# A change to a kernel

A Trainium2 kernel in raw Bass. Each change is traced through the code before it is run; then its result is given, and at the end why.

## The inputs

From the reference program:

~~~python
D_MODEL = 1024
BATCH = 1
SEQ = 512
DEPTH = 2
HEAD_DIM = 64
N_HEADS_A = D_MODEL // HEAD_DIM
WIDTH_A = N_HEADS_A * HEAD_DIM
N_Q_HEADS_B = D_MODEL // HEAD_DIM
N_KV_HEADS_B = 4
GROUP_B = N_Q_HEADS_B // N_KV_HEADS_B
WIDTH_B = N_Q_HEADS_B * HEAD_DIM
KV_WIDTH_B = N_KV_HEADS_B * HEAD_DIM
WINDOW = 128
Q_BLOCK = 128
ROT_DIM = HEAD_DIM // 4
ROPE_THETA = 500000.0
EPS = 1e-6
N_A_LAYERS = DEPTH // 2
N_B_LAYERS = DEPTH - N_A_LAYERS
DEPTH_2 = 1
D_MIX = D_MODEL
HG_HEADS = 4
HG_DK = 128
HG_DV = 128
HG_WIDTH = HG_HEADS * HG_DV
HG_CHUNK = 64
SA_HEADS = 4
SA_HEAD_DIM = 64
SA_WIDTH = SA_HEADS * SA_HEAD_DIM
IDX_HEADS = 8
IDX_DIM = 32
IDX_TOPK_MAX = 256
IDX_TOPK_DIV = 4
CV_WIDTH = D_MIX - HG_WIDTH - SA_WIDTH
CV_WIDTH_FILTER = 31
D_FF = 4 * D_MODEL
N_MOD = 6
NEG_BIG = -1e30
TINY = 1e-30
D_IN = sum(IN_SIZES)
_drawn_inputs = setup_inputs
def setup_inputs(seed=0):
    out = dict(first_inputs(seed))
    for name, value in second_inputs(seed + 1).items():
        if name != "x":
            out[name + "_2"] = value
    return out
def setup_inputs(seed=0):
    import zlib
    import numpy as np
    out = dict(_drawn_inputs(seed))
    spreads = {}
    factors = {'norm_a_g': 7.429,
     'b_forget': 4.405,
     'qnorm_a_g': 8.0,
     'knorm_a_g': 8.0,
     'kv_norm_g': 8.0,
     'knorm_b_g': 8.0,
     'norm_b_g': 8.0,
     'qnorm_b_g': 8.0,
     'sinks': 64.0,
     'norm_mix_w_2': 31.368,
     'hg_onorm_w_2': 64.0,
     'cv_b_2': 200.0,
     'cv_ln_w_2': 200.0,
     'cv_ln_b_2': 200.0,
     'ada_b_2': 7.212,
     'norm_mlp_w_2': 8.0,
     'cv_w_2': 12.502,
     'mlp_w1_2': 7.846,
     'mlp_w2_2': 7.245}
    for name, (base, spread) in spreads.items():
        noise = np.random.default_rng([zlib.crc32(name.encode()), seed]).standard_normal(out[name].shape)
        drawn = base * np.exp(spread * noise) if base else spread * noise
        out[name] = __import__('jax').numpy.asarray(drawn.astype(out[name].dtype))
    for name, factor in factors.items():
        out[name] = (out[name] * factor).astype(out[name].dtype)
    return out
~~~

## The kernel

This version passes the check below. Parts that the changes do not touch are left out, as marked.

~~~python
import math
import numpy as np
import concourse.bass as bass
from concourse import mybir
from contextlib import ExitStack
D = 1024
SEQ = 512
P = 128
KT = D // P
NQ = SEQ // P
DH = 64
WIDTH_A = 1024
EPS = 1e-6
SLOTS = 4
AHEAD = 3
# ... lines 16 to 21 left out
VEC = {}
# ... lines 23 to 30 left out
TURN_PARTS = [6.28125, _second, TWO_PI - 6.28125 - _second]
PI_DOWN = 3.1415925
# ... lines 33 to 42 stand in the diff
        self.slot = (base + j) % SLOTS
        self.of_slot = i * (per // SLOTS) + (base + j) // SLOTS
        self.of_pair = i * (per // 2) + (base + j) // 2
        self.bank = (base + j) % 2
        self.of_bank = i * (per // 2) + (base + j) // 2
# ... lines 48 to 55 left out
def wait(eng, sem, value):
    if not isinstance(value, int) or value > 0:
        eng.wait_ge(sem, value)
# ... lines 59 to 75 left out
        self.eng, self.sem, self.base, self.here, self.i, self.per = eng, sem, 0, 0, 0, 0
# ... lines 77 to 81 left out
def repeated(eng, turns, body, link=None, first=0):
# ... lines 83 to 101 left out
def build(nc, a, out):
# ... lines 103 to 106 left out
    with ctx:
        def sb(name, shape, dt=f32):
            return ctx.enter_context(nc.sbuf_tensor(name, shape, dt))
        sems = {}
        def sem(name):
            counter, base = AFTER.get(name, (name, 0))
            if counter not in sems:
                sems[counter] = ctx.enter_context(nc.semaphore(counter))
            return sems[counter]
        def since(name):
            return AFTER.get(name, (name, 0))[1]
# ... lines 118 to 125 left out
        ident = sb("ident", [P, P])
# ... lines 127 to 139 left out
        cs = sb("cs", [P, 2, SEQ])
        cosb, sinb = cs[:, 0, :], cs[:, 1, :]
        scr = sb("scr", [P, 4096])
# ... lines 143 to 148 left out
        tmp = sb("tmp", [P, 2, SEQ])
        qraw, kraw, vraw = sb("qraw", [P, SEQ]), sb("kraw", [P, SEQ]), sb("vraw", [P, SEQ])
        zraw, th = sb("zraw", [P, SEQ]), sb("th", [P, SEQ])
# ... lines 152 to 155 left out
        og = sb("og", [P, SEQ])
# ... lines 157 to 177 left out
        LOW, ASUM, ASHARE, AFREE = range(4)
        sa = sb("sa", [P, 2, 4, 2, NQ])
        TOP, NEGM, SUM, SINKE, TOTAL, SHARE = range(6)
        bs = sb("bs", [P, 2, 6, 2, NQ])
        MEAN, SQUARE, ROOT, MINUS = range(4)
# ... lines 183 to 185 left out
        sqT, skT, svT = cbias, kd[:, 0:2, :], [vraw[:, :], zraw[:, :]]
        svp = vb[:, :, :, :].rearrange("p a b c -> p (a b c)").rearrange("p (q d) -> p q d", q=NQ)
        ca, cb, cth2 = [rms[:, 1, :], rinv[:, 1, :]], tmp, sq
        TAPS = 30
        cx = scr[:, 3072:4096].rearrange("p (c s) -> p c s", c=2)
# ... lines 191 to 200 stand in the diff
        state = scr[:, 1024:1408].rearrange("p (c k) -> p c k", c=3)
# ... lines 202 to 206 left out
        S = [ctx.enter_context(nc.psum_tensor(f"S{n}", [P, SEQ], f32)) for n in range(2)]
        T = [ctx.enter_context(nc.psum_tensor(f"T{n}", [P, SEQ], f32)) for n in range(2)]
        O = ctx.enter_context(nc.psum_tensor("O", [P, SEQ], f32))
        N = ctx.enter_context(nc.psum_tensor("N", [P, SEQ], f32))
        w_here = [sem(f"w_here{n}") for n in range(2)]
        w_hi, w_lo, gemm_done = sem("w_hi"), sem("w_lo"), sem("gemm_done")
        UA, UOA, UKV, UB, UOB, UI, UH, UOM, UM = 1, 33, 41, 45, 61, 69, 82, 98, 106
# ... lines 214 to 216 left out
        A_ROUND = [[(3, 0, 4 * P)], [(2, 0, 3 * P)], [(1, 0, 2 * P), (0, 2 * P, P)]]
        A_BLOCKS = [[(3, 0), (3, 1), (3, 2), (3, 3)], [(2, 0), (2, 1), (2, 2)], [(1, 0), (1, 1), (0, 0)]]
# ... lines 219 to 228 left out
        KE, QE, LV0 = 0, 1, 2
# ... lines 230 to 264 left out
            sp.wait_ge(sem("a_o"), 24)
# ... lines 266 to 311 left out
        def _(pool):
            g = nc.gpsimd
            link = Link(pool, sem("pool_link"))
            def split_lo(u):
                pool.wait_ge(w_hi, u.n + 1)
                wait(pool, gemm_done, u.n - (SLOTS - 1))
                g.tensor_tensor(wL[:, u.slot], w32[:, u.slot % 2], wH[:, u.slot].bitcast(f32),
                                ALU.subtract).then_inc(w_lo, 1)
            def split_next(u):
                if u.n + AHEAD < NU:
                    split_lo(Unit(u.n + AHEAD))
# ... lines 323 to 336 left out
            for n in range(2):
                pool.wait_ge(sem("cg_softplus"), n + 1)
                link(g.tensor_scalar(cx[:, n, :], cb[:, n, :], 0.0, None, ALU.min))
                g.tensor_tensor(cth2[:, n, :], cx[:, n, :], cth2[:, n, :], ALU.subtract).then_inc(sem("cg_logsig"), 1)
            pool.wait_ge(sem("cg_sigmoid"), 2)
            for k in range(2):
                g.tensor_tensor(cx[:, k, :], ca[k], cth2[:, k, :], ALU.mult).then_inc(sem("conv_in"), 1)
            def add_terms(first, last_):
                for n in range(first, last_):
                    pool.wait_ge(sem("conv_term"), n + 3)
                    wait(pool, sem("conv_added"), n - 1)
# ... lines 348 to 369 stand in the diff
                split_lo(Unit(UH + AHEAD, j))
            for n in range(8):
                split_next(Unit(UOM, n))
# ... lines 373 to 377 left out
        mm = nc.tensor.matmul
        v, s = nc.vector, nc.scalar
        def rsqrt_scalar(link, which, scale, taken, done, mean=None):
            mean = rms[:, which, :] if mean is None else mean
            link(s.activation(rinv[:, which, :], N[:, :], ACT.Ln, bias=epsc[:, 0:1], scale=scale))
            s.activation(mean, N[:, :], ACT.Identity, bias=epsc[:, 0:1], scale=scale).then_inc(taken, 1)
            link(s.activation(rinv[:, which, :], rinv[:, which, :], ACT.Exp, scale=-0.5))
            s.activation(sq[:, which, :], rinv[:, which, :], ACT.Square).then_inc(done, 1)
        def rsqrt_vector(link, which, mean=None, root=None):
# ... lines 387 to 395 left out
        def square(act, key, k, x_ready, before=0):
# ... lines 397 to 402 left out
        def norm_high(act, key, tiles=range(KT)):
            _, _, shift, H, L = NORMS[key]
            for k in tiles:
                act.wait_ge(sem(f"h32_{key}"), k + 1 + since(f"h32_{key}"))
                bias = 0.0 if shift is None else modT[:, shift + k:shift + k + 1]
# ... lines 408 to 458 left out
        FIRST, SECOND = range(KT // 2), range(KT // 2, KT)
        def silu_scalar_1(act, link, ph, n, z, th):
            link(s.activation(th, z, ACT.Abs))
            link(s.activation(th, th, ACT.Exp, scale=-1.0))
            s.activation(th, th, ACT.Ln, bias=1.0).then_inc(sem(f"{ph}_softplus"), 1)
# ... lines 464 to 467 left out
        def silu_scalar_2(act, ph, n, th):
            act.wait_ge(sem(f"{ph}_logsig"), n + 1 + since(f"{ph}_logsig"))
            s.activation(th, th, ACT.Exp).then_inc(sem(f"{ph}_sigmoid"), 1)
# ... lines 471 to 533 left out
            wait(pe, sem("a_logits"), 8 * n + 2 * r)
# ... lines 535 to 541 left out
                last.then_inc(sem("a_scores"), 1)
# ... lines 543 to 547 left out
                dve.wait_ge(sem("a_scores"), 2 * turn + h + 1)
                wait(dve, sem("a_pT"), 2 * turn - 3 + h)
# ... lines 550 to 553 left out
                                           accum_out=sa[:, n % 2, LOW, h, q:q + 1]).then_inc(sem("a_logits"), 1)
# ... lines 555 to 561 left out
                    act.wait_ge(sem("a_logits"), done)
                    part = slot[:, h * 512 + at:h * 512 + at + w]
                    s.activation(part, part, ACT.Exp, bias=sa[:, n % 2, LOW, h, q:q + 1], scale=-1.0,
                                 accum_out=sa[:, n % 2, ASUM, h, q:q + 1]).then_inc(sem("a_exps"), 1)
# ... lines 566 to 569 left out
                pe.wait_ge(sem("a_exps"), 8 * n + 2 * r + (h + 1) * len(A_ROUND[r]))
                wait(pe, sem("a_pT_out"), 2 * turn + h - 1)
# ... lines 572 to 576 left out
                last.then_inc(sem("a_pT"), 1)
        def take_turned_a(act, n, r):
            turn = 3 * n + r
            slot = ringT[:, turn % 2 * 1024:turn % 2 * 1024 + 1024]
            w = len(A_BLOCKS[r]) * P
            for h in range(2):
                act.wait_ge(sem("a_pT"), 2 * turn + h + 1)
                wait(act, sem("a_o"), turn - 1)
                s.activation(slot[:, h * 512:h * 512 + w], T[h][:, 0:w], ACT.Copy).then_inc(sem("a_pT_out"), 1)
        def mix_a(pe, n, r):
            turn = 3 * n + r
            slot = ringT[:, turn % 2 * 1024:turn % 2 * 1024 + 1024]
            if r == 0:
                wait(pe, sem("a_gated"), n)
            pe.wait_ge(sem("a_pT_out"), 2 * turn + 2)
# ... lines 592 to 595 left out
            last.then_inc(sem("a_o"), 1)
        def shares_a(dve, n):
            dve.wait_ge(sem("a_exps"), 8 * n + 8)
            v.reciprocal(sa[:, n % 2, ASHARE], sa[:, n % 2, ASUM]).then_inc(sem("a_share"), 1)
        wide_a = tmp[:, 0, :]
        def widen_a(act, n):
            act.wait_ge(sem("a_share"), n + 1)
            wait(act, sem("a_spread"), n)
            s.activation(wide_a.rearrange("p (q h d) -> p q h d", q=NQ, h=2),
                         sa[:, n % 2, ASHARE].rearrange("p h q -> p q h").unsqueeze(3).broadcast_to((P, NQ, 2, DH)), ACT.Copy
                         ).then_inc(sem("a_wide"), 1)
        def spread_a(pe, n):
            pe.wait_ge(sem("a_wide"), n + 1)
# ... lines 609 to 611 left out
            last.then_inc(sem("a_spread"), 1)
        def gate_a(dve, link, n):
            dve.wait_ge(sem("a_silu"), n + 1)
            wait(dve, sem("a_gated_lo"), n)
            dve.wait_ge(sem("a_o"), 3 * n + 3)
            link(v.tensor_tensor(og[:, :], O[:, :], sg[:, :], ALU.mult))
            dve.wait_ge(sem("a_spread"), n + 1)
            v.tensor_tensor(og[:, :], og[:, :], N[:, :], ALU.mult).then_inc(sem("a_gated"), 1)
        def take_v(act, m):
            u = unit_a(m, 2)
# ... lines 622 to 710 stand in the diff
        def low_c(dve, t):
            dve.wait_ge(sem("a_gated_hi"), 9 + t)
            v.tensor_tensor(lo1[:, 4 + t, :], og[:, :], hi1[:, 4 + t, :].bitcast(f32), ALU.subtract).then_inc(sem("a_gated_lo"), 1)
        def take_az(act, link, n):
# ... lines 715 to 717 left out
            s.activation(zraw[:, :], G[u.bank][:, :], ACT.Copy).then_inc(sem("a_zraw"), 1)
# ... lines 719 to 752 left out
        def exps_b(act, n, r):
            st = bs[:, n % 2]
            act.wait_ge(sem("b_negmax"), 2 * n + r + 1)
            for h in range(2):
                wait(act, sem("b_pT"), 4 * n + 2 * r + h - 1)
                for q, at, w in B_ROUND[r]:
                    s.activation(pb[:, h * 512 + at:h * 512 + at + w], S[h][:, at:at + w], ACT.Exp,
                                 bias=st[:, NEGM, h, q:q + 1], scale=bq[:, n % 2, ROOT, h, q:q + 1],
# ... lines 761 to 876 left out
        def _(pe):
# ... lines 878 to 886 left out
                wait(pe, sem("a_pT_out"), 6 * m - 1)
# ... lines 888 to 1033 left out
            def index_scores(first, last_):
                for n in range(first, last_):
                    q, lo = 1 + n // 8, 32 * (n % 4)
                    wait(pe, sem("i_acc"), n - 3)
                    mm(index_bank(n)[:, 0:(q + 1) * P], iqT[lo:lo + 32, n % 8 // 4, q * P:(q + 1) * P],
                       ik4[lo:lo + 32, 0:(q + 1) * P], start=True, stop=True, tile_position=(lo, 0)).then_inc(sem("i_scores"), 1)
            def gemm_i(n, part=range(KT)):
                gemm(pe, Unit(UI, n), hi2, lo2, mark("i_raw", n - 1), part=part)
            gemm_i(3)
            pe.wait_ge(sem("i_raw"), 3)
            for q in range(NQ):
                last = nc.tensor.transpose(T[0][:, q * P:(q + 1) * P], vraw[:, q * P:(q + 1) * P], ident[:, :])
# ... lines 1046 to 1060 stand in the diff
                for q in range(NQ):
                    last = nc.tensor.transpose(T[n][:, q * P:(q + 1) * P], svT[n][:, q * P:(q + 1) * P], ident[:, :])
# ... lines 1063 to 1069 stand in the diff
                last.then_inc(sem("h_gturn"), 1)
# ... lines 1071 to 1076 stand in the diff
                    pe.wait_ge(sem("h_a0"), t + 1 + since("h_a0"))
                elif j > 4 or t:
                    pe.wait_ge(sem("h_aT"), (7 * t + j - 2 if j > 4 else 7 * t - 1 + j) + since("h_aT"))
                for c in range(3 if j == KE else 4):
                    last = mm(S[j % 2][:, c * P:(c + 1) * P], gT[:, c * P:(c + 1) * P], steps[j], start=True, stop=True)
# ... lines 1082 to 1088 stand in the diff
                for c in range(NQ):
                    if p == 2:
                        last = mm(out_[0:64, c, :], x[:, c * P:c * P + 64], x[:, c * P + 64:(c + 1) * P], start=True, stop=True)
                        continue
                    for b in range(2):
                        at = slice(c * P + 64 * b, c * P + 64 * b + 64)
                        last = mm(out_[64 * b:64 * b + 64, c, :], hk[:, at] if p < 2 else x[:, at],
                                  hq[:, at] if p == 1 else x[:, at], start=True, stop=True)
                last.then_inc(sem("h_products"), 1)
# ... lines 1098 to 1103 stand in the diff
            def turn_h(t):
                pe.wait_ge(sem("h_raw2"), t + 1 + since("h_raw2"))
# ... lines 1106 to 1147 left out
            def gemm_h(t, j, part=range(KT)):
                free = [mark("h_raw2", t) if t else mark("i_raw", 12), mark("h_raw3", t) if t else mark("i_raw", 13),
                        mark("h_klog", t + 1), mark("h_raw1", t + 1)][j]
                gemm(pe, Unit(UH + 4 * t + j), hi2, lo2, free, part=part)
# ... lines 1152 to 1156 left out
            def fill(t, k):
# ... lines 1158 to 1164 left out
                else:
                    if k % 2 == 0:
                        output_m(k // 2 - 2, (4, 5))
                        output_m(k // 2 - 2, (6, 7))
# ... lines 1169 to 1179 stand in the diff
                fill(t, 1)
                diff(t, LV0 + 1)
# ... lines 1182 to 1204 left out
                if t < 3:
# ... lines 1206 to 1244 stand in the diff
            outputs(3)
# ... lines 1246 to 1264 left out
        def _(act):
            link = Link(act, sem("act_link"))
# ... lines 1267 to 1271 left out
            def split_next(u):
                if u.n + AHEAD < NU:
                    split_hi(Unit(u.n + AHEAD))
# ... lines 1275 to 1307 left out
                wait(act, sem("a_logits"), (n - 1) * 8)
# ... lines 1309 to 1431 left out
            norm_high(act, "mix")
            split_next(Unit(UI, 0))
            places = ([(iqT[:, 0, :], 1.0), (iqT[:, 1, :], 1.0), (vraw[:, :], 1.0)] +
                      [(ca[0], 1.0), (ca[1], 1.0), (cb[:, 0, :], 1.0), (cb[:, 1, :], 1.0)] +
                      [(sqT[:, n, :], SA_SCALE) for n in range(2)] + [(skT[:, n, :], 1.0) for n in range(2)] +
                      [(svT[n], 1.0) for n in range(2)])
            def raw(n):
                u = Unit(UI, n)
# ... lines 1440 to 1446 stand in the diff
                if n < 12:
                    split_next(Unit(UI, n + 1))
            for n in range(3):
                raw(n)
            act.wait_ge(sem("i_raw"), 3)
# ... lines 1452 to 1454 left out
            def terms(first, last_):
                if first == 0:
                    act.wait_ge(sem("conv_in"), 2)
                    for k in range(2):
                        s.activation(cacc[:, k, :], cx[:, k, :], ACT.Identity, scale=tapT[:, 2 * TAPS + k:2 * TAPS + k + 1],
                                     bias=vecT[:, VEC["cv_b_2"] + k:VEC["cv_b_2"] + k + 1]).then_inc(sem("conv_term"), 1)
                for n in range(first, last_):
                    back = TAPS - n // 2
                    wait(act, sem("conv_added"), n - 1)
                    s.activation(term[n % 2][:, 0:SEQ - back], cx[:, n % 2, 0:SEQ - back], ACT.Copy, scale=tapT[:, n:n + 1]
                                 ).then_inc(sem("conv_term"), 1)
            def relu_i(first, last_):
                for n in range(first, last_):
# ... lines 1468 to 1512 stand in the diff
                    act.wait_ge(sem("h_products"), 8 * t + 1 + base)
                elif e == 5:
# ... lines 1515 to 1521 left out
                if e == 0:
                    act.wait_ge(sem("h_g"), t + 1 + since("h_g"))
                    s.activation(decay_at(t, 0), gl, ACT.Exp).then_inc(sem("h_exp"), 1)
# ... lines 1525 to 1532 left out
            def raw_h(t, j, dst, *used):
                u = Unit(UH + 4 * t + j)
                act.wait_ge(gemm_done, u.n + 1)
                wait(act, *used)
                s.activation(dst[:, :], G[u.bank][:, :], ACT.Copy).then_inc(sem(f"h_raw{j}"), 1)
            def forget(t):
                u = Unit(UH + 4 * t)
                act.wait_ge(gemm_done, u.n + 1)
                if t:
                    act.wait_ge(sem("h_k"), t + since("h_k"))
                silu_scalar_1(act, link, "hf", t, G[u.bank][:, :], th[:, :])
            def keys(t):
                act.wait_ge(sem("h_klog"), t + 1 + since("h_klog"))
                if t:
                    act.wait_ge(sem("h_x"), 9 * t + since("h_x"))
                    act.wait_ge(sem("h_products"), 8 * t - 6 + since("h_products"))
                s.activation(hk, klog, ACT.Exp, scale=-1.0).then_inc(sem("h_k"), 1)
            def queries(t):
                raw_h(t, 1, qraw, sem("h_q"), t + since("h_q"))
                act.wait_ge(sem("h_raw1"), t + 1 + since("h_raw1"))
                silu_scalar_1(act, link, "hq", t, qraw[:, :], kraw[:, :])
# ... lines 1554 to 1562 left out
            def gated_h(t):
                act.wait_ge(sem("h_gated"), t + 1 + since("h_gated"))
                s.activation(hi1[:, t, :], og[:, :], ACT.Copy).then_inc(sem("h_gated_hi"), 1)
            def take_ke(t):
                act.wait_ge(sem("h_keT"), t + 1)
                wait(act, sem("h_update"), t + since("h_update"))
                s.activation(keT[:, :, :], T[0][:, 0:384].rearrange("p (c k) -> p c k", c=3), ACT.Copy).then_inc(sem("h_keT_out"), 1)
            def take_first(t):
                act.wait_ge(sem("h_products"), 8 * t + 3 + since("h_products"))
                wait(act, sem("h_o"), t + since("h_o"))
                s.activation(a0, half_of(2)[0:64], ACT.Copy).then_inc(sem("h_a0"), 1)
            def take_hv(t):
                act.wait_ge(sem("h_vturn"), t + 1 + since("h_vturn"))
                wait(act, sem("h_o"), t + since("h_o"))
                s.activation(vp[:, :, :], T[0][:, :].rearrange("p (c k) -> p c k", c=4), ACT.Copy).then_inc(sem("h_v"), 1)
            def split_h(n):
# ... lines 1579 to 1595 stand in the diff
                else:
                    high_c(act, 1)
# ... lines 1598 to 1600 left out
                if t == 3:
                    for k in range(2):
                        act.wait_ge(sem("cv_gated"), k + 1)
                        s.activation(hi1[:, 6 + k, :], cv_th[k], ACT.Copy).then_inc(sem("cv_gated_hi"), 1)
# ... lines 1605 to 1647 left out
                        act.wait_ge(sem("conv_centred"), k + 1)
                        s.activation(csq[:, k, :], cacc[:, k, :], ACT.Square).then_inc(sem("conv_sq"), 1)
# ... lines 1650 to 1667 stand in the diff
            root_h(3)
# ... lines 1669 to 1695 left out
        def _(dve):
            link = Link(dve, sem("dve_link"))
            def split_lo(u):
                dve.wait_ge(w_hi, u.n + 1)
                wait(dve, gemm_done, u.n - (SLOTS - 1))
                v.tensor_tensor(wL[:, u.slot], w32[:, u.slot % 2], wH[:, u.slot].bitcast(f32),
                                ALU.subtract).then_inc(w_lo, 1)
# ... lines 1703 to 1835 left out
            def gates(t):
                u = Unit(UH + 4 * t)
                dve.wait_ge(sem("hf_softplus"), t + 1 + since("hf_softplus"))
                if t:
                    dve.wait_ge(sem("h_exp"), 9 * t - 8 + since("h_exp"))
                    dve.wait_ge(sem("h_gturn"), t + since("h_gturn"))
                v.scalar_tensor_tensor(out=gl, in0=G[u.bank][:, :], scalar=0.0, in1=th[:, :], op0=ALU.min,
                                       op1=ALU.subtract).then_inc(sem("h_g"), 1)
                v.scalar_tensor_tensor(out=klog, in0=G[u.bank][:, :], scalar=0.0, in1=th[:, :], op0=ALU.max,
                                       op1=ALU.add).then_inc(sem("h_klog"), 1)
            def take_g(t):
# ... lines 1847 to 1849 left out
                v.tensor_scalar(gT, T[0][:, :], LN_TINY, None, ALU.max).then_inc(sem("h_gT"), 1)
            def take_sv(n):
                dve.wait_ge(sem("sv_turned"), n + 1)
                v.tensor_copy(svp[:, :, n * P:(n + 1) * P], T[n][:, :].rearrange("p (q d) -> p q d", q=NQ)
                              ).then_inc(sem("sv_out"), 1)
            def queries_1(t):
                silu_vector_1(dve, "hq", t, qraw[:, :], kraw[:, :])
            def queries_2(t):
                dve.wait_ge(sem("hq_sigmoid"), t + 1 + since("hq_sigmoid"))
                if t:
                    dve.wait_ge(sem("h_x"), 9 * t + since("h_x"))
# ... lines 1861 to 1877 stand in the diff
                relu = [S[0], S[1], T[1], O][n % 4][:, 0:w]
                dve.wait_ge(sem("i_relu"), n + 1)
                if h == 0:
                    v.tensor_scalar(part, relu, iwp[:, q, h:h + 1], None, ALU.mult).then_inc(sem("i_acc"), 1)
                else:
# ... lines 1883 to 1910 stand in the diff
                here = decay_at(t, e)
# ... lines 1912 to 1919 left out
                elif x == 3:
                    if t >= 2:
                        dve.wait_ge(sem("h_o"), t - 1 + since("h_o"))
                    v.tensor_tensor(cs[:, t % 2, :], here, hq, ALU.mult).then_inc(sem("h_x"), 1)
# ... lines 1924 to 1981 left out
                                    ).then_inc(sem("cv_gated_lo"), 1)
# ... lines 1983 to 1996 stand in the diff
                joined(t, 0)
# ... lines 1998 to 2023 left out
                if t < 3:
                    gates(t + 1)
                silu_vector_2(dve, "h", t, zraw[:, :], zsig, mark("h_gated", t))
                if t < 3:
# ... lines 2028 to 2035 stand in the diff
            normed_h(3)
# ... lines 2037 to 2124 left out
    turn = np.zeros((P, P), f32)
# ... lines 2126 to 2131 left out
    at = np.arange(P)
# ... lines 2133 to 2136 left out
    at = np.arange(64)
# ... lines 2138 to 2161 left out
~~~

## The check

Each version is built for the chip and then run in the instruction-level simulator with its race detector on. The run must end, and the outputs must be finite and agree with the reference within bounds. A version can fail by a data race, a semaphore race, a deadlock, NaN or inf, wrong values, a read of memory that it has not written, or a refusal by the build. The simulator fills memory that was never written with NaN and refuses most reads of bytes that still belong to an earlier tile.

## Change 1, to the kernel above

~~~diff
--- before.py
+++ after.py
@@ -33,10 +33,12 @@
 TOPK = 128
 SA_SCALE, IDX_SCALE = 64 ** -0.5, 32 ** -0.5
 LN_TINY = math.log(1e-30)
-I_COLUMNS = [2816, 2944, 3072, 3112, 3240, 3368, 3496, 2048, 2176, 2304, 2432, 2560, 2688]
-CONV_I = [0, 2, 4, 6, 8, 10, 12, 14, 16]
-CONV_C = [16, 19, 22, 25, 28, 31, 34]
-CONV_W = [34 + 2 * n for n in range(14)]
+I_COLUMNS = [2816, 2944, 3072, 3112, 3240, 3368, 3496, 2560, 2688, 2048, 2304, 2176, 2432]
+CONV_I = [0, 2, 4, 6, 8]
+CONV_C = [8, 11, 14, 17, 20, 23, 24]
+CONV_W = [24 + 3 * n for n in range(9)] + [50, 52, 54, 56, 58, 60]
+C_TURNS = [(0, 2), (0, 1), (1, 2), (1, 1), (0, 0), (1, 0)]
+C_DONE = [0, 4, 6, 10, 12, 14, 16]
 class Unit:
     def __init__(self, base, j=0, i=0, per=0):
         self.n = i * per + (base + j)
@@ -191,10 +193,10 @@
         cacc, term = cb, ca
         cv_th = ca
         gl, klog = rms[:, 0, :], th[:, :]
-        gT, zsig, hmean = [scr[:, at:at + SEQ] for at in (1408, 1920, 2432)]
+        gT, zsig, hmean = [scr[:, at:at + SEQ] for at in (0, 1920, 2432)]
         csq = cbias
         hk, hq = qkv[:, 0:SEQ], qkv[:, SEQ:2 * SEQ]
-        keT = scr[:, 0:384].rearrange("p (c k) -> p c k", c=3)
+        keT = scr[:, 1408:1792].rearrange("p (c k) -> p c k", c=3)
         aT = scr[:, 512:768].rearrange("p (c k) -> p c k", c=4)
         a0 = scr[0:64, 768:1024].rearrange("p (c k) -> p c k", c=4)
         steps = [flat[:, 1280 + P * n:1280 + P * (n + 1)] for n in range(6)] + [pair1[:, :], turnm[:, :]]
@@ -348,22 +350,23 @@
                     back = TAPS - n // 2
                     g.tensor_tensor(cacc[:, n % 2, back:SEQ], cacc[:, n % 2, back:SEQ], term[n % 2][:, 0:SEQ - back], ALU.add
                                     ).then_inc(sem("conv_added"), 1)
-            for n in range(7, 13):
+            split_next(Unit(UI, 7))
+            split_next(Unit(UI, 8))
+            add_terms(CONV_I[0], CONV_I[1])
+            for n in range(9, 12):
                 split_next(Unit(UI, n))
-                add_terms(CONV_I[n - 7], CONV_I[n - 6])
-            for j in range(2):
+                add_terms(CONV_I[n - 8], CONV_I[n - 7])
+            split_next(Unit(UI, 12))
+            for j in range(4):
                 split_lo(Unit(UH + AHEAD, j))
-                add_terms(CONV_I[j + 6], CONV_I[j + 7])
-            for n in range(6):
-                add_terms(CONV_C[n], CONV_C[n + 1])
-                if n in (2, 4):
-                    split_lo(Unit(UH + AHEAD, n // 2 + 1))
+                add_terms(CONV_C[j], CONV_C[j + 1])
+            add_terms(CONV_C[4], CONV_C[6])
             for n in range(8):
                 if n in (4, 6):
                     split_lo(Unit(UH + AHEAD, n // 2 + 2))
                 add_terms(CONV_W[n], CONV_W[n + 1])
-            for n in range(5):
-                if n % 2 == 0:
+            for n in range(6):
+                if n in (0, 2, 4):
                     split_lo(Unit(UH + AHEAD, n // 2 + 6))
                 add_terms(CONV_W[n + 8], CONV_W[n + 9])
             for j in range(9, 16):
@@ -622,89 +625,91 @@
             act.wait_ge(gemm_done, u.n + 1)
             wait(act, sem("a_vturn"), m)
             s.activation(vraw[:, :], G[u.bank][:, :], ACT.Copy).then_inc(sem("a_vraw"), 1)
-        slotT_c, wide_c = scr[:, 2048:3072], cs[:, 0, :]
-        def slot_c(turn):
-            return scr[:, turn % 2 * 1024:turn % 2 * 1024 + 1024]
-        def scores_c(pe, t, r):
-            wait(pe, sem("a_logits"), 8 * (8 + t) + 2 * r)
+        slotT_c, wide_c = scr[:, 2048:3072], cs
+        def slot_c(k):
+            return scr[:, k % 2 * 1024:k % 2 * 1024 + 1024]
+        def scores_c(pe, k):
+            t, r = C_TURNS[k]
+            pe.wait_ge(sem("i_raw"), 11 + 2 * t)
+            pe.wait_ge(sem("i_acc"), 24)
             for i, (q, at, w) in enumerate(A_ROUND[r]):
                 for h in range(2):
+                    if i == 0 and k:
+                        pe.wait_ge(sem("a_logits"), 64 + C_DONE[k - 1] + (h + 1) * (C_DONE[k] - C_DONE[k - 1]) // 2)
                     lo, hi = h * DH, (h + 1) * DH
                     last = mm(S[h][:, at:at + w], sqT[lo:hi, t, q * P:(q + 1) * P], skT[lo:hi, t, 0:w], start=(i == 0),
                               stop=(i == len(A_ROUND[r]) - 1))
                     if i == len(A_ROUND[r]) - 1:
                         last.then_inc(sem("a_scores"), 1)
-        def logits_c(dve, t, r):
-            n, turn = 8 + t, 24 + 3 * t + r
+        def logits_c(dve, k):
+            t, r = C_TURNS[k]
             for h in range(2):
-                dve.wait_ge(sem("a_scores"), 2 * turn + h + 1)
-                dve.wait_ge(sem("a_pT"), 2 * turn - 3 + h)
+                dve.wait_ge(sem("a_scores"), 48 + 2 * k + h + 1)
+                dve.wait_ge(sem("a_pT"), 45 + 2 * k + h)
                 for q, at, w in A_ROUND[r]:
-                    v.memset(sa[:, n % 2, AFREE, h, q:q + 1], 0.0)
-                    v.tensor_tensor_reduce(out=slot_c(turn)[:, h * 512 + at:h * 512 + at + w], in0=S[h][:, at:at + w],
+                    v.memset(sa[:, t, AFREE, h, q:q + 1], 0.0)
+                    v.tensor_tensor_reduce(out=slot_c(k)[:, h * 512 + at:h * 512 + at + w], in0=S[h][:, at:at + w],
                                            in1=sel[:, A_AT[q]:A_AT[q] + w], scale=-1.0, scalar=HUGE, op0=ALU.add, op1=ALU.min,
-                                           accum_out=sa[:, n % 2, LOW, h, q:q + 1]).then_inc(sem("a_logits"), 1)
-        def exps_c(act, t, r):
-            n, turn = 8 + t, 24 + 3 * t + r
-            done = 8 * n + 2 * r
+                                           accum_out=sa[:, t, LOW, h, q:q + 1]).then_inc(sem("a_logits"), 1)
+        def exps_c(act, k):
+            t, r = C_TURNS[k]
+            done = 64 + C_DONE[k]
             for h in range(2):
                 for q, at, w in A_ROUND[r]:
                     done += 1
                     act.wait_ge(sem("a_logits"), done)
-                    part = slot_c(turn)[:, h * 512 + at:h * 512 + at + w]
-                    s.activation(part, part, ACT.Exp, bias=sa[:, n % 2, LOW, h, q:q + 1], scale=-1.0,
-                                 accum_out=sa[:, n % 2, ASUM, h, q:q + 1]).then_inc(sem("a_exps"), 1)
-        def turn_c(pe, t, r):
-            n, turn = 8 + t, 24 + 3 * t + r
+                    part = slot_c(k)[:, h * 512 + at:h * 512 + at + w]
+                    s.activation(part, part, ACT.Exp, bias=sa[:, t, LOW, h, q:q + 1], scale=-1.0,
+                                 accum_out=sa[:, t, ASUM, h, q:q + 1]).then_inc(sem("a_exps"), 1)
+        def turn_c(pe, k):
+            t, r = C_TURNS[k]
             for h in range(2):
-                pe.wait_ge(sem("a_exps"), 8 * n + 2 * r + (h + 1) * len(A_ROUND[r]))
-                pe.wait_ge(sem("a_pT_out"), 2 * turn + h - 1)
+                pe.wait_ge(sem("a_exps"), 64 + C_DONE[k] + (h + 1) * len(A_ROUND[r]))
+                pe.wait_ge(sem("a_pT_out"), 47 + 2 * k + h)
+                if k == 0:
+                    pe.wait_ge(sem("sv_out"), h + 1)
+                elif k == 5 and h == 0:
+                    pe.wait_ge(sem("h_gT"), 1 + since("h_gT"))
                 for i in range(len(A_BLOCKS[r])):
                     last = nc.tensor.transpose(T[h][:, i * P:(i + 1) * P],
-                                               slot_c(turn)[:, h * 512 + i * P:h * 512 + (i + 1) * P], ident[:, :])
+                                               slot_c(k)[:, h * 512 + i * P:h * 512 + (i + 1) * P], ident[:, :])
                 last.then_inc(sem("a_pT"), 1)
-        def take_turned_c(act, t, r):
-            turn = 24 + 3 * t + r
-            w = len(A_BLOCKS[r]) * P
+        def take_turned_c(act, k):
+            w = len(A_BLOCKS[C_TURNS[k][1]]) * P
             for h in range(2):
-                act.wait_ge(sem("a_pT"), 2 * turn + h + 1)
-                act.wait_ge(sem("a_o"), turn)
+                act.wait_ge(sem("a_pT"), 48 + 2 * k + h + 1)
+                act.wait_ge(sem("a_o"), 24 + k)
                 s.activation(slotT_c[:, h * 512:h * 512 + w], T[h][:, 0:w], ACT.Copy).then_inc(sem("a_pT_out"), 1)
-        def mix_c(pe, t, r):
-            n, turn = 8 + t, 24 + 3 * t + r
-            if r == 0:
-                pe.wait_ge(sem("a_gated"), n)
-            pe.wait_ge(sem("a_pT_out"), 2 * turn + 2)
+        def mix_c(pe, k):
+            t, r = C_TURNS[k]
+            pe.wait_ge(sem("sv_out"), 2)
+            pe.wait_ge(sem("a_pT_out"), 50 + 2 * k)
             for i, (q, kt) in enumerate(A_BLOCKS[r]):
                 for h in range(2):
-                    last = mm(O[h * DH:(h + 1) * DH, q * P:(q + 1) * P], svp[:, kt, (2 * t + h) * DH:(2 * t + h + 1) * DH],
+                    last = mm([O, N][t][h * DH:(h + 1) * DH, q * P:(q + 1) * P],
+                              svp[:, kt, (2 * t + h) * DH:(2 * t + h + 1) * DH],
                               slotT_c[:, h * 512 + i * P:h * 512 + (i + 1) * P], start=(kt == 0), stop=(kt == q))
             last.then_inc(sem("a_o"), 1)
         def shares_c(dve, t):
-            n = 8 + t
-            dve.wait_ge(sem("a_exps"), 8 * n + 8)
-            v.reciprocal(sa[:, n % 2, ASHARE], sa[:, n % 2, ASUM]).then_inc(sem("a_share"), 1)
+            dve.wait_ge(sem("a_exps"), 64 + C_DONE[5 + t])
+            v.reciprocal(sa[:, t, ASHARE], sa[:, t, ASUM]).then_inc(sem("a_share"), 1)
         def widen_c(act, t):
-            n = 8 + t
-            act.wait_ge(sem("a_share"), n + 1)
-            act.wait_ge(sem("a_spread"), n)
-            s.activation(wide_c.rearrange("p (q h d) -> p q h d", q=NQ, h=2),
-                         sa[:, n % 2, ASHARE].rearrange("p h q -> p q h").unsqueeze(3).broadcast_to((P, NQ, 2, DH)), ACT.Copy
+            act.wait_ge(sem("a_share"), 9 + t)
+            s.activation(wide_c[:, t, :].rearrange("p (q h d) -> p q h d", q=NQ, h=2),
+                         sa[:, t, ASHARE].rearrange("p h q -> p q h").unsqueeze(3).broadcast_to((P, NQ, 2, DH)), ACT.Copy
                          ).then_inc(sem("a_wide"), 1)
         def spread_c(pe, t):
-            n = 8 + t
-            pe.wait_ge(sem("a_wide"), n + 1)
-            pe.wait_ge(sem("a_gated"), n)
+            pe.wait_ge(sem("a_wide"), 9 + t)
+            pe.wait_ge(sem("a_pT_out"), 60)
             for q in range(NQ):
-                last = mm(N[:, q * P:(q + 1) * P], wide_c[:, q * P:(q + 1) * P], ident[:, :], start=True, stop=True)
+                last = mm(T[1 - t][:, q * P:(q + 1) * P], wide_c[:, t, q * P:(q + 1) * P], ident[:, :], start=True, stop=True)
             last.then_inc(sem("a_spread"), 1)
         def gate_c(dve, link, t):
-            n = 8 + t
-            dve.wait_ge(sem("a_gated_lo"), n)
-            dve.wait_ge(sem("a_o"), 3 * n + 3)
-            link(v.tensor_copy(og[:, :], O[:, :]))
-            dve.wait_ge(sem("a_spread"), n + 1)
-            v.tensor_tensor(og[:, :], og[:, :], N[:, :], ALU.mult).then_inc(sem("a_gated"), 1)
+            dve.wait_ge(sem("a_gated_lo"), 8 + t)
+            dve.wait_ge(sem("a_o"), 29 + t)
+            link(v.tensor_copy(og[:, :], [O, N][t][:, :]))
+            dve.wait_ge(sem("a_spread"), 9 + t)
+            v.tensor_tensor(og[:, :], og[:, :], T[1 - t][:, :], ALU.mult).then_inc(sem("a_gated"), 1)
         def high_c(act, t):
             act.wait_ge(sem("a_gated"), 9 + t)
             s.activation(hi1[:, 4 + t, :], og[:, :], ACT.Copy).then_inc(sem("a_gated_hi"), 1)
@@ -1046,15 +1051,14 @@
             last.then_inc(sem("iw_turned"), 1)
             pe.wait_ge(sem("ik_here"), 64)
             for k in range(KT):
-                index_scores(2 * k, 2 * k + 2)
+                index_scores(k, k + 1)
                 gemm_i(4, (k,))
-            for k in range(KT):
-                index_scores(16 + k, 17 + k)
-                gemm_i(5, (k,))
-            for n in range(6, 13):
-                gemm_i(n)
+            for n in range(5, 9):
+                for k in range(0, KT, 2):
+                    index_scores(2 * n - 2 + k // 2 + 2 * (n - 5), 2 * n - 1 + k // 2 + 2 * (n - 5))
+                    gemm_i(n, (k, k + 1))
             def turn_sv(n):
-                pe.wait_ge(sem("i_raw"), 12 + n)
+                pe.wait_ge(sem("i_raw"), 8 + n)
                 pe.wait_ge(sem("iw_there"), 1)
                 pe.wait_ge(sem("i_acc"), 24)
                 pe.wait_ge(sem("mod"), 1)
@@ -1063,7 +1067,9 @@
                 last.then_inc(sem("sv_turned"), 1)
             def turn_g(t):
                 pe.wait_ge(sem("h_g"), t + 1 + since("h_g"))
-                if t:
+                if t == 0:
+                    pe.wait_ge(sem("a_pT_out"), 57)
+                else:
                     pe.wait_ge(sem("h_state"), 3 * t + since("h_state"))
                 for c in range(NQ):
                     last = nc.tensor.transpose(T[0][:, c * P:(c + 1) * P], gl[:, c * P:(c + 1) * P], ident[:, :])
@@ -1071,6 +1077,8 @@
             def diff(t, j):
                 if j == KE:
                     pe.wait_ge(sem("h_gT"), t + 1 + since("h_gT"))
+                if t == 0 and j < 2:
+                    pe.wait_ge(sem("a_logits"), 79 + j)
                 if j in (2, 3):
                     pe.wait_ge(sem("h_exp"), 9 * t + j + since("h_exp"))
                 elif j == 4:
@@ -1082,7 +1090,9 @@
                 last.then_inc(sem("h_diff"), 1)
             def product(t, p):
                 pe.wait_ge(sem("h_x"), 9 * t + [2, 2, 3, 5, 6, 7, 8, 9][p] + since("h_x"))
-                if p == 0 and t:
+                if p == 0 and t == 0:
+                    pe.wait_ge(sem("c_gated"), 1 + since("c_gated"))
+                elif p == 0:
                     pe.wait_ge(sem("h_aT"), 7 * t - 5 + since("h_aT"))
                 x = decay_at(t, [0, 0, 3, 4, 5, 6, 7, 8][p])
                 out_ = half_of(p)
@@ -1098,6 +1108,8 @@
             def turn_ke(t):
                 pe.wait_ge(sem("h_x"), 9 * t + 1 + since("h_x"))
                 pe.wait_ge(sem("h_gT"), t + 1 + since("h_gT"))
+                if t == 0:
+                    pe.wait_ge(sem("c_gated"), 2 + since("c_gated"))
                 for c in range(3):
                     last = nc.tensor.transpose(T[0][:, c * P:(c + 1) * P], decay_at(t, 1)[:, c * P:(c + 1) * P], ident[:, :])
                 last.then_inc(sem("h_keT"), 1)
@@ -1169,11 +1181,13 @@
                     else:
                         output_m(k // 2 - 2, (0, 1))
             def window(t):
-                diff(t, KE)
+                if t:
+                    diff(t, KE)
                 if t == 2:
                     conv_sqsum()
                 fill(t, 0)
-                diff(t, QE)
+                if t:
+                    diff(t, QE)
                 diff(t, LV0)
                 if t:
                     outputs(t - 1)
@@ -1206,39 +1220,44 @@
                     turn_g(t + 1)
                 product(t, 7)
                 fill(t, 7)
-            gemm_h(0, 0)
+            gemm_i(9)
             turn_sv(0)
-            gemm_h(0, 1)
             turn_sv(1)
-            pe.wait_ge(sem("sv_out"), 2)
-            scores_c(pe, 0, 0)
+            gemm_i(10)
+            scores_c(pe, 0)
+            gemm_i(11)
+            turn_c(pe, 0)
+            scores_c(pe, 1)
+            gemm_i(12)
+            mix_c(pe, 0)
+            gemm_h(0, 0, FIRST)
+            turn_c(pe, 1)
+            scores_c(pe, 2)
+            gemm_h(0, 0, SECOND)
+            mix_c(pe, 1)
+            gemm_h(0, 1, FIRST)
+            turn_c(pe, 2)
+            scores_c(pe, 3)
+            gemm_h(0, 1, SECOND)
+            mix_c(pe, 2)
             gemm_h(0, 2, FIRST)
-            scores_c(pe, 0, 1)
-            turn_c(pe, 0, 0)
+            turn_c(pe, 3)
+            scores_c(pe, 4)
             gemm_h(0, 2, SECOND)
-            mix_c(pe, 0, 0)
-            scores_c(pe, 0, 2)
-            turn_c(pe, 0, 1)
+            mix_c(pe, 3)
             gemm_h(0, 3, FIRST)
-            mix_c(pe, 0, 1)
-            scores_c(pe, 1, 0)
-            turn_c(pe, 0, 2)
-            mix_c(pe, 0, 2)
+            scores_c(pe, 5)
+            turn_c(pe, 4)
+            pe.wait_ge(sem("steps_here"), 48)
+            turn_g(0)
+            gemm_h(0, 3, SECOND)
+            mix_c(pe, 4)
+            turn_c(pe, 5)
+            diff(0, KE)
+            diff(0, QE)
+            mix_c(pe, 5)
             spread_c(pe, 0)
-            scores_c(pe, 1, 1)
-            turn_c(pe, 1, 0)
-            gemm_h(0, 3, SECOND)
-            mix_c(pe, 1, 0)
-            scores_c(pe, 1, 2)
-            turn_c(pe, 1, 1)
-            mix_c(pe, 1, 1)
-            turn_c(pe, 1, 2)
-            mix_c(pe, 1, 2)
             spread_c(pe, 1)
-            pe.wait_ge(sem("steps_here"), 48)
-            pe.wait_ge(sem("a_pT_out"), 60)
-            pe.wait_ge(sem("a_logits"), 80)
-            turn_g(0)
             for t in range(4):
                 window(t)
             output_m(0, (2,))
@@ -1440,7 +1459,7 @@
                 act.wait_ge(gemm_done, u.n + 1)
                 if n == 3:
                     act.wait_ge(sem("lo_mix"), KT + since("lo_mix"))
-                if n == 11:
+                if n == 7:
                     act.wait_ge(sem("iw_turned"), 1)
                     act.wait_ge(sem("ik_here"), 64)
                 s.activation(places[n][0], G[u.bank][:, :], ACT.Copy, scale=places[n][1]).then_inc(sem("i_raw"), 1)
@@ -1468,45 +1487,61 @@
                     act.wait_ge(sem("i_scores"), n + 1)
                     bank = [S[0], S[1], T[1], O][n % 4][:, 0:(n // 8 + 2) * P]
                     s.activation(bank, bank, ACT.Relu, scale=IDX_SCALE).then_inc(sem("i_relu"), 1)
-            relu_i(0, 16)
+            relu_i(0, 8)
             raw(4)
-            relu_i(16, 24)
+            relu_i(8, 12)
             raw(5)
+            silu_scalar_1(act, link, "cg", 0, cb[:, 0, :], cth2[:, 0, :])
+            relu_i(12, 16)
             raw(6)
-            act.wait_ge(sem("i_raw"), 7)
-            for k in range(2):
-                silu_scalar_1(act, link, "cg", k, cb[:, k, :], cth2[:, k, :])
+            silu_scalar_1(act, link, "cg", 1, cb[:, 1, :], cth2[:, 1, :])
+            relu_i(16, 20)
+            raw(7)
             for k in range(2):
                 silu_scalar_2(act, "cg", k, cth2[:, k, :])
-            for n in range(7, 13):
-                raw(n)
-                terms(CONV_I[n - 7], CONV_I[n - 6])
+            relu_i(20, 24)
+            raw(8)
+            terms(CONV_I[0], CONV_I[1])
+            raw(9)
+            terms(CONV_I[1], CONV_I[2])
+            raw(10)
+            exps_c(act, 0)
+            terms(CONV_I[2], CONV_I[3])
+            raw(11)
+            take_turned_c(act, 0)
+            terms(CONV_I[3], CONV_I[4])
             def attend_c():
-                exps_c(act, 0, 0)
+                exps_c(act, 1)
+                raw(12)
+                split_h(0)
                 terms(CONV_C[0], CONV_C[1])
-                take_turned_c(act, 0, 0)
-                exps_c(act, 0, 1)
+                take_turned_c(act, 1)
+                forget(0)
+                split_h(1)
+                exps_c(act, 2)
+                terms(CONV_C[1], CONV_C[2])
+                take_turned_c(act, 2)
+                queries(0)
+                split_h(2)
+                exps_c(act, 3)
+                terms(CONV_C[2], CONV_C[3])
+                take_turned_c(act, 3)
+                silu_scalar_2(act, "hq", 0, kraw[:, :])
+                keys(0)
                 raw_h(0, 2, vraw, sem("sv_turned"), 1)
-                terms(CONV_C[1], CONV_C[2])
-                take_turned_c(act, 0, 1)
-                exps_c(act, 0, 2)
-                terms(CONV_C[2], CONV_C[3])
-                split_h(2)
+                split_h(3)
+                terms(CONV_C[3], CONV_C[5])
+                exps_c(act, 4)
+                take_turned_c(act, 4)
+                raw_h(0, 3, zraw, sem("sv_turned"), 2)
+                exps_c(act, 5)
+                act.wait_ge(sem("a_scores"), 60)
+                decay(0, 0)
+                take_turned_c(act, 5)
                 widen_c(act, 0)
-                take_turned_c(act, 0, 2)
-                exps_c(act, 1, 0)
-                terms(CONV_C[3], CONV_C[4])
-                take_turned_c(act, 1, 0)
-                high_c(act, 0)
-                exps_c(act, 1, 1)
-                terms(CONV_C[4], CONV_C[5])
-                split_h(3)
-                raw_h(0, 3, zraw, sem("sv_turned"), 2)
-                take_turned_c(act, 1, 1)
-                exps_c(act, 1, 2)
+                decay(0, 1)
                 widen_c(act, 1)
                 terms(CONV_C[5], CONV_C[6])
-                take_turned_c(act, 1, 2)
             def decay(t, e):
                 base = since("h_products")
                 if e == 4:
@@ -1579,17 +1614,18 @@
                 split_hi(Unit(UH + AHEAD + n))
             def window(t):
                 def conv_terms(slot):
-                    if t < 2 and 8 * t + slot < 13:
+                    if t < 2 and 8 * t + slot < len(CONV_W) - 1:
                         terms(CONV_W[8 * t + slot], CONV_W[8 * t + slot + 1])
                 if t:
                     queries(t)
-                decay(t, 1)
-                if t:
+                    decay(t, 1)
                     split_h(4 * t + 2)
                 conv_terms(0)
                 if t:
                     silu_scalar_2(act, "hq", t, kraw[:, :])
                 decay(t, 2)
+                if t == 0:
+                    high_c(act, 0)
                 decay(t, 3)
                 if t:
                     square_h(t - 1)
@@ -1650,18 +1686,7 @@
                 if t == 2:
                     for k in range(2):
                         silu_scalar_2(act, "cv", k, cv_th[k])
-            act.wait_ge(sem("i_acc"), 24)
-            forget(0)
-            split_h(0)
-            terms(CONV_I[6], CONV_I[7])
-            queries(0)
-            split_h(1)
-            terms(CONV_I[7], CONV_I[8])
-            silu_scalar_2(act, "hq", 0, kraw[:, :])
-            keys(0)
             attend_c()
-            act.wait_ge(sem("a_scores"), 60)
-            decay(0, 0)
             for t in range(4):
                 window(t)
             square_h(3)
@@ -1861,17 +1886,7 @@
                     dve.wait_ge(sem("h_products"), 8 * t - 6 + since("h_products"))
                 v.scalar_tensor_tensor(out=hq, in0=qraw[:, :], scalar=P ** -0.5, in1=kraw[:, :], op0=ALU.mult,
                                        op1=ALU.mult).then_inc(sem("h_q"), 1)
-            def between(n):
-                if n == 4:
-                    gates(0)
-                if n == 6:
-                    take_sv(0)
-                if n == 10:
-                    take_sv(1)
-                    queries_1(0)
-                if n == 13:
-                    queries_2(0)
-            for n in range(24):
+            def accumulate(n):
                 q, h = 1 + n // 8, n % 8
                 w = (q + 1) * P
                 part = sel[:, A_AT[q]:A_AT[q] + w]
@@ -1883,28 +1898,39 @@
                     dve.wait_ge(sem("i_acc"), n)
                     v.scalar_tensor_tensor(out=part, in0=relu, scalar=iwp[:, q, h:h + 1], in1=part, op0=ALU.mult,
                                            op1=ALU.add).then_inc(sem("i_acc"), 1)
+            def between(q, n):
+                if q == 1:
+                    accumulate(8 + n)
+                elif q == 2:
+                    if n in (3, 4):
+                        take_sv(n - 3)
+                    elif n == 9:
+                        logits_c(dve, 0)
+                elif n == 0:
+                    logits_c(dve, 1)
+                elif n == 4:
+                    logits_c(dve, 2)
+                elif n == 8:
+                    gates(0)
+                elif n == 9:
+                    logits_c(dve, 3)
+                elif n == 11:
+                    queries_1(0)
+                elif n == 14:
+                    queries_2(0)
+            for n in range(8):
+                accumulate(n)
             for q in range(1, NQ):
                 part = sel[:, A_AT[q]:A_AT[q] + (q + 1) * P]
                 own = sel[:, A_AT[q] + q * P:A_AT[q] + (q + 1) * P]
                 dve.wait_ge(sem("i_acc"), 8 * q)
                 link(v.tensor_tensor(own, own, causal, ALU.add))
                 for n in range(TOPK // 8):
-                    if q == 3:
-                        between(n)
                     link(v.max(best[:, n % 2, :], part))
                     link(v.match_replace(part, best[:, n % 2, :], part, -HUGE))
+                    between(q, n)
                 link(v.tensor_scalar(part, part, -HUGE, -NEG, ALU.is_equal, ALU.mult))
                 link(v.tensor_scalar(part, part, NEG, None, ALU.add))
-            for r in range(3):
-                logits_c(dve, 0, r)
-            shares_c(dve, 0)
-            logits_c(dve, 1, 0)
-            gate_c(dve, link, 0)
-            logits_c(dve, 1, 1)
-            low_c(dve, 0)
-            logits_c(dve, 1, 2)
-            shares_c(dve, 1)
-            gate_c(dve, link, 1)
             q4 = lambda x: x.rearrange("p (c k) -> p c k", c=4)
             def operand(t, x):
                 e = [1, 0, 3, 2, 4, 5, 6, 7, 8][x]
@@ -1983,14 +2009,14 @@
             def window(t):
                 if t:
                     queries_1(t)
-                operand(t, 0)
+                    operand(t, 0)
                 if t:
                     joined(t - 1, 7)
                 if t == 3:
                     conv_gate()
                 if t:
                     queries_2(t)
-                operand(t, 1)
+                    operand(t, 1)
                 operand(t, 2)
                 operand(t, 3)
                 operand(t, 4)
@@ -2028,8 +2054,17 @@
                     take_g(t + 1)
                 if t == 1:
                     conv_centre()
+            logits_c(dve, 4)
+            logits_c(dve, 5)
+            dve.wait_ge(sem("a_pT"), 58)
             link(v.memset(scr[:, 512:768], 0.0))
             take_g(0)
+            shares_c(dve, 0)
+            shares_c(dve, 1)
+            operand(0, 0)
+            gate_c(dve, link, 0)
+            operand(0, 1)
+            gate_c(dve, link, 1)
             for t in range(4):
                 window(t)
             joined(3, 7)
~~~

### Trace

1. Hunks in order.
- Constants: `I_COLUMNS[7:13]` reordered; `CONV_*` recut; `C_TURNS` and `C_DONE` added.
- Buffers: `gT` moves to `scr[0:512]`, `keT` to `scr[1408:1792]`.
- Pool: `split_lo`/`add_terms` order changes.
- `*_c` helpers: indexed by turn k; outputs in O and N, spreads in T[1], T[0]; `wide_c` is both halves of `cs`.
- PE: `index_scores` interleaved with gemms 4 to 8; `turn_sv` waits `i_raw` 8+n; new waits in `turn_g`, `diff`, `product`, `turn_ke`; prologue rewritten.
- ACT: wait for `iw_turned` moved from n=11 to n=7; relu, raw and silu interleaved; `act.wait_ge(sem("i_raw"), 7)` removed; `attend_c` absorbs forget, queries and keys.
- DVE: `between(q, n)` spreads accumulation and logits over the top-k; operands 0 and 1 of t=0 come before `window`.

2. Do the turn counts agree? `A_ROUND` has 1, 1 and 2 entries, so with two heads rounds 0, 1, 2 give 2, 2, 4 logits. `C_TURNS` then yields 4, 2, 4, 2, 2, 2, with prefix sums 0, 4, 6, 10, 12, 14, 16, which equal `C_DONE`. For k=2, h=0, `scores_c` waits 64+4+1=69, the one logit of k=1 head 0. `exps_c` starts at 64+`C_DONE[k]` in the same h, q order as `logits_c`. The counts agree.

3. Do the conv terms pair between ACT and Pool? Pool covers `CONV_I` 0 to 8, `CONV_C` 8 to 20 in four pieces, then to 24. ACT covers 0 to 8 in four calls, then 8, 11, 14, 17 to 23, 23 to 24. `CONV_W` has 15 entries: Pool takes intervals 0 to 7 and 8 to 13; ACT's guard is `len(CONV_W) - 1` = 14. Both end at 60.

4. Are the weight splits one per unit? On Pool, `split_next(Unit(UI, 12))` splits 69+12+3=84, the next is UH+3=85, and offsets 0 to 3, then 4, 5, then 6, 7, 8, then 9 follow. On ACT, `raw(11)` splits 69+12+3=84 and `split_h(0)` splits 85. No unit is missed.

5. Does the index loop cover 24 scores? Gemm 4 carries 0 to 7. n=5 gives 8 to 11, n=6 gives 12 to 15, n=7 gives 16 to 19, n=8 gives 20 to 23. The DVE does 0 to 7 first and 8 to 23 inside q=1, before q=2 waits `i_acc` 16. Each score waits `i_acc` n-3, so a four-bank cycle is kept.

6. Do the raws land where the readers look? The old columns 2048 to 2432 are q and k, and 2560, 2688 are v, matching `places[7..12]` = sqT0, sqT1, skT0, skT1, svT0, svT1. The new columns are v0, v1, q0, k0, q1, k1. The printed `places` list is not in the diff, and `raw` still writes `places[n][0]`. So `sqT[0]` gets v0 times `SA_SCALE`, `sqT[1]` gets v1, `skT[0]` gets q0, `skT[1]` gets k0. Moreover `turn_sv(0)` waits only `i_raw` 8, while `svT[0]` (`vraw`) is written by `raw(11)`; it transposes what `raw(2)` left. Those values are finite and wrong.

7. Is that also a race on `vraw` or `zraw`? `raw(11)` waits for `gemm_done` of gemm 11, which the PE issues after `turn_sv`; the Trainium skill's TensorE page says matmuls complete in program order. So the overwrite follows the transposes. `raw(12)` on `zraw` is closed alike. `scores_c` needs `i_raw` 11 or 13, which cover the actual writers of its operands (7 and 9; 8 and 10).

8. Who orders the gate input on ACT? `places[5]` is `cb[:, 0, :]`, written by `raw(5)` with `.then_inc(sem("i_raw"), 1)`. The next calls are `split_next(Unit(UI, 6))` and then `silu_scalar_1(act, link, "cg", 0, cb[:, 0, :], cth2[:, 0, :])`, whose first instruction is `link(s.activation(th, z, ACT.Abs))`. The link follows the read, so it cannot order it. The old code had `act.wait_ge(sem("i_raw"), 7)` ahead of both calls, and the diff removes it without a substitute. The same shape recurs: `raw(6)` writes `cb[:, 1, :]`, then silu for k=1 reads it.

9. Does something else order that read? `relu_i(8, 12)` comes before `raw(5)`, so its waits precede the write. The `split_hi` body is left out. Any `gemm_done` condition on slot reuse for UI+9 needs unit UI+5 finished, which `raw(5)` itself already waited for; gemm 6 waits only `i_raw` 5, meaning `raw(4)`, so reaching it says nothing about the write. The skill's Bass-independent evidence is on the VectorE page: a same-engine read after write with no semaphore can be stale, and it measured a ScalarE accumulator read the same way. The ScalarE FIFO orders issue, not visibility. Neighbouring code treats it so: `queries` runs `raw_h(0, 1, ...)` and then waits `h_raw1` before silu reads `qraw`. Nothing printed orders `cb` here.

10. Could the prologue deadlock earlier? Turn 0 goes `scores_c(0)`, `logits_c(0)` at q=2 n=9, `exps_c(0)`, `turn_c(0)`, `take_turned_c(0)`, `mix_c(0)`. `gates(0)` at q=3 n=8 needs `forget(0)`, behind `take_turned_c(1)`, which needs logits 1 at n=0. `turn_g(0)` waits `a_pT_out` 57, the first half of turn 4, issued by ACT before `raw_h(0, 3)`. `turn_c(5)` waits `h_gT`, which the DVE reaches after logits 5 and `a_pT` 58, turn 4. No cycle is seen. `c_gated` depends on the `AFTER` table, which is left out, so nothing rests on it.

11. Do the bank moves conflict? `spread_c` into T[1] and T[0] waits `a_pT_out` 60, after which ACT no longer reads T. `turn_ke` writes T[0] after `c_gated` 2, if that name maps to the gates. `gT` over slot 0 is written by `take_g` after `a_pT` 58, so turn 4's slot has been transposed. These hold on the printed lines.

12. Weighing. Two faults stand: the unordered ACT write and read of `cb[:, 0, :]`, met early, and the unpermuted `places`, which spoils the attention on any schedule but shows only in the final comparison. The race detector should report the first during the run, before values are compared. The forecast is a data race, with wrong values as the alternative if the left-out `split_hi` orders the read.

Verdict before the run: it fails with a data race (chance of passing: 4 in 100).

### Result

The version failed with a data race.

~~~text
RaceCondition: Single-core race (core 0)
READ(tmp) without proper synchronization with prior op WRITE(tmp) which is Activation instruction #705, but this READ is only synchronized with Activation instructions through #698.
Prior Instruction I-9062 : ACT Activation wait:S[gemm_done]>=75 out=[dt.float32@tmp_set:[[1024, 128], [1, 512]]] in=[dt.float32@G0_set:[[512, 128], [1, 512]], 0, 1, 0] func=ActivationFunctionType.Copy  update:S[i_raw]++1
Current Instruction I-9066 : ACT Activation out=[dt.float32@sq_set:[[1024, 128], [1, 512]]] in=[dt.float32@tmp_set:[[1024, 128], [1, 512]], 0, 1, 0] func=ActivationFunctionType.Abs  update:S[act_link]++1
~~~

## Trying a fix

Step 8: I-9062 is `raw(5)`, I-9066 the `Abs`; waits of 6 and 7 order both `cb` halves. Step 6's `places` is permuted too. Unnoticed: `gate_c(1)` waits `a_gated_lo` 9, but `low_c(0)` was dropped; no printed line raises `c_gated`, while `gate_c` raises `a_gated` to 9, 10.

~~~diff
--- before.py
+++ after.py
@@ -1092,5 +1092,5 @@
                 pe.wait_ge(sem("h_x"), 9 * t + [2, 2, 3, 5, 6, 7, 8, 9][p] + since("h_x"))
                 if p == 0 and t == 0:
-                    pe.wait_ge(sem("c_gated"), 1 + since("c_gated"))
+                    pe.wait_ge(sem("a_gated"), 9)
                 elif p == 0:
                     pe.wait_ge(sem("h_aT"), 7 * t - 5 + since("h_aT"))
@@ -1110,5 +1110,5 @@
                 pe.wait_ge(sem("h_gT"), t + 1 + since("h_gT"))
                 if t == 0:
-                    pe.wait_ge(sem("c_gated"), 2 + since("c_gated"))
+                    pe.wait_ge(sem("a_gated"), 10)
                 for c in range(3):
                     last = nc.tensor.transpose(T[0][:, c * P:(c + 1) * P], decay_at(t, 1)[:, c * P:(c + 1) * P], ident[:, :])
@@ -1453,6 +1453,6 @@
             places = ([(iqT[:, 0, :], 1.0), (iqT[:, 1, :], 1.0), (vraw[:, :], 1.0)] +
                       [(ca[0], 1.0), (ca[1], 1.0), (cb[:, 0, :], 1.0), (cb[:, 1, :], 1.0)] +
-                      [(sqT[:, n, :], SA_SCALE) for n in range(2)] + [(skT[:, n, :], 1.0) for n in range(2)] +
-                      [(svT[n], 1.0) for n in range(2)])
+                      [(svT[n], 1.0) for n in range(2)] +
+                      [place for n in range(2) for place in ((sqT[:, n, :], SA_SCALE), (skT[:, n, :], 1.0))])
             def raw(n):
                 u = Unit(UI, n)
@@ -1492,7 +1492,9 @@
             relu_i(8, 12)
             raw(5)
+            act.wait_ge(sem("i_raw"), 6)
             silu_scalar_1(act, link, "cg", 0, cb[:, 0, :], cth2[:, 0, :])
             relu_i(12, 16)
             raw(6)
+            act.wait_ge(sem("i_raw"), 7)
             silu_scalar_1(act, link, "cg", 1, cb[:, 1, :], cth2[:, 1, :])
             relu_i(16, 20)
@@ -2065,4 +2067,5 @@
             gate_c(dve, link, 0)
             operand(0, 1)
+            low_c(dve, 0)
             gate_c(dve, link, 1)
             for t in range(4):
~~~

`raw(5)` and `raw(6)` bring `i_raw` to 6 and 7, so both `Abs` reads follow their writes. `places` now matches v0, v1, q0, k0, q1, k1. `low_c(0)` needs `high_c(0)`, behind `decay(0, 2)`; the printed PE order reaches `diff(0, LV0)` without `gate_c(1)`, so no cycle is seen. Left-out waits in `decay` and `fill`, and buffers reused earlier by this large reordering, may still hide a race or a deadlock. Chance of passing: 60 in 100.

The patched version passed the check.

The patched version passes, so with all hunks together no race is reported, the run ends and the values agree; no hunk ran alone, and it was not run on a chip. The failing run stopped at the race, so the hang and the wrong values are read from the printed lines and were not seen in a run. The waits cure the race and keep the interleaving. The `c_gated` swap guesses at the left-out `AFTER`, which may map that name to `a_gated` with base 8. The failing run never tested those waits, so their need is not shown.

## Why change 1 failed

The deciding rule, shown by the message and by `queries`, which waits `h_raw1` before its silu, is that a ScalarE read of bytes written by an earlier ScalarE instruction needs an explicit drain between the two or a wait that can be met only after the writer has completed, for example on the writer's semaphore or through a chain over another engine. Before the change, one `act.wait_ge(sem("i_raw"), 7)` ahead of both silu calls supplied it.

The hang has its own rule: a wait can be met only if the increments it counts are made somewhere and do not lie behind it. `low_c(0)` also protects `og`, whose low part must be taken before `gate_c(1)` overwrites it.

Harm on a chip is unclear. The Trainium skill's VectorE page gives stale same-engine reads measured on trn2, for ScalarE an accumulator output used as the next op's scale. For the cases it measured, it gives one intervening DVE op as enough to remove the hazard. Here `split_next` lies between the two ScalarE instructions, and the body of the `split_hi` it calls is left out.

The trace in hindsight. The forecast was right, and step 8 decided it.

Step 10's "No cycle is seen" misses a hang. The DVE would stop at `gate_c(dve, link, 1)`, because the change removed `low_c(dve, 0)` and so the first of the two `a_gated_lo` increments. The patched version puts the call back and ends.

Step 12's "Two faults stand" should be three, and behind the race comes that hang, ahead of wrong values.

Step 6's unpermuted `places` is a real fault by the printed columns; the patched version reorders the list and its values agree. Step 9 rested partly on the left-out `split_hi`; the message settles that nothing ordered the read. Step 11's clause that ACT no longer reads T after `a_pT_out` 60 holds only for the attention turns, since `take_ke` reads T[0] later. Steps 10 and 11 left `c_gated` to the unseen `AFTER`, and the patched version, which no longer uses the name, does not settle it.

To carry over. When a change interleaves calls that shared one wait, check that each moved read on the same engine still comes after an explicit drain behind its writer, or after a wait, direct or through another engine, that its writer's completion must precede. When a block is deleted, check that every increment it held that a remaining wait counts is still made, and does not lie behind that wait.
